# A change to a kernel

A Trainium2 kernel in Tile. Each change is traced through the code before it is run; then its result is given, and at the end why.

## The inputs

From the reference program:

~~~python
D_MODEL = 1024
BATCH = 1
SEQ = 2048
DEPTH = 1
GLA_HEADS = 4
GLA_DV = 96
GLA_DK = 48
GLA_QK = GLA_HEADS * GLA_DK
GLA_WIDTH = GLA_HEADS * GLA_DV
GLA_RANK = 16
GLA_TAU = 16.0
GLA_CHUNK = 64
DSA_HEADS = 4
DSA_HEAD_DIM = 64
DSA_WIDTH = DSA_HEADS * DSA_HEAD_DIM
DSA_IDX_HEADS = 8
DSA_IDX_DIM = 32
DSA_TOPK = 256
DSA_QBLOCK = 128
S5_GROUPS = 24
S5_GROUP_CH = 16
S5_STATE = 64
S5_WIDTH = S5_GROUPS * S5_GROUP_CH
D_MIX = GLA_WIDTH + DSA_WIDTH + S5_WIDTH
IN_SIZES = (GLA_QK, GLA_QK, GLA_WIDTH, GLA_RANK, GLA_WIDTH,
            DSA_WIDTH, DSA_WIDTH, DSA_WIDTH, DSA_IDX_HEADS * DSA_IDX_DIM, DSA_IDX_DIM, DSA_IDX_HEADS,
            S5_WIDTH)
D_IN = 2616
MOE_GROUPS = 4
MOE_EXPERTS_PER_GROUP = 8
MOE_EXPERTS = MOE_GROUPS * MOE_EXPERTS_PER_GROUP
MOE_TOPK = 2
MOE_HIDDEN = 512
MOE_BLOCK = 128
RMS_EPS = 1e-6
kernel_name = 'hybrid_gla_dsa_s5_hier_moe_block'
~~~

## The kernel

This version passes the check below. Parts that the changes do not touch are left out, as marked.

~~~python
import math
from statistics import NormalDist
from contextlib import ExitStack
import concourse.bass as bass
import concourse.tile as tile
from concourse import mybir
F32 = mybir.dt.float32
F32R = mybir.dt.float32r
BF = mybir.dt.bfloat16
I32 = mybir.dt.int32
U32 = mybir.dt.uint32
AF = mybir.ActivationFunctionType
# ... lines 13 to 16 left out
P = 128
T = 2048
D = 1024
KD = D // P
NB = T // P
# ... lines 22 to 31 left out
def body(tc, x, c, ada_w, ada_b, norm1_g, w_in, gla_gate_w, gla_gate_b, gla_norm_g, dsa_norm_g,
         s5_a_re, s5_a_im, s5_log_step, s5_b_re, s5_b_im, s5_c_re, s5_c_im, s5_d, s5_glu_w,
         s5_glu_b, s5_norm_g, w_out, norm2_g, router_grp_w, router_grp_b, router_exp_w,
# ... lines 35 to 38 left out
    V, S, G, TE = nc.vector, nc.scalar, nc.gpsimd, nc.tensor
    con = es.enter_context(tc.tile_pool(name="con", bufs=1))
    dr = es.enter_context(tc.tile_pool(name="dr", bufs=1, space=DRAM))
# ... lines 42 to 56 left out
    ident = con.tile([P, P], F32, name="ident")
    V.tensor_scalar(ident, jmp, 0.0, None, op0=OP.is_equal)
    ones = con.tile([P, P], F32, name="ones")
    V.memset(ones, 1.0)
    mod_d = dr.tile([4, D], F32, name="mod_d")
# ... lines 62 to 70 left out
    S.activation(th, cc, AF.Tanh, scale=0.5)
# ... lines 72 to 91 left out
    def modulate_sum(u, pool):
        cs = slice(2 * D + u * 256, 2 * D + u * 256 + 256)
# ... lines 94 to 101 left out
    def modulate_row(u, acc, pool, pr):
        r, c = u // 4, u % 4
        for k in range(2):
            TE.matmul(pr, ones[:, 0:1], acc[:, k], start=(k == 0), stop=(k == 1))
        ab = pool.tile([1, 256], F32, name="ab", bufs=1)
        nc.sync.dma_start(ab, ada_b[0:1, 2 * D + u * 256:2 * D + u * 256 + 256])
        V.scalar_tensor_tensor(ab, pr, 1.0 if r == 2 else 0.0, ab, op0=OP.add, op1=OP.add)
        nc.sync.dma_start(mod_d[r:r + 1, c * 256:c * 256 + 256], ab)
# ... lines 110 to 125 left out
    mask_d = dr.tile([NB, P, T], BF, name="mask_d")
    score_d = dr.tile([NB, P, T], F32, name="score_d")
    wsrc = w_in[0].rearrange("(k p) f -> p k f", p=P)
    def split(dst_hi, dst_lo, src):
        S.activation(dst_hi, src, AF.Copy)
        V.tensor_sub(dst_lo, src, dst_hi.bitcast(F32))
    def mm3(ps, st, mv, k, last, first=0):
        TE.matmul(ps, st[0], mv[0], start=(k == first), stop=False)
        TE.matmul(ps, st[0], mv[1], start=False, stop=False)
        TE.matmul(ps, st[1], mv[0], start=False, stop=(k == last))
    def load_split(stage, dst, segs, n, off=0, tag="wstage", bufs=2, eng=None):
        kn = KD * P // max(n, P) // (2 if n % P else 1)
        kn = 1 << (kn.bit_length() - 1)
        for k0 in range(0, KD, kn):
# ... lines 140 to 144 left out
            S.activation(d[0], w, AF.Copy)
# ... lines 146 to 149 left out
    def tok_weights(job, w2, stage, **kw):
        off, segs = 0, []
        for src, n, _, _ in job:
            segs.append((wsrc[:, :, src:src + n], off))
            off += n
        load_split(stage, w2, segs, off, **kw)
    def tok_block(job, b, xh, xl, w2, pool, ps):
        N = sum(n for _, n, _, _ in job)
        for k in range(KD):
            mm3(ps[:, :N], (xh(k), xl(k)), (w2[0][:, k, :N], w2[1][:, k, :N]), k, KD - 1)
        ot = pool.tile([P, 512], F32, name="ot", bufs=2)
        off = 0
        for _, n, dst, c0 in job:
            o, p_ = ot[:, off:off + n], ps[:, off:off + n]
            if dst is r_d:
                S.activation(o, p_, AF.Tanh, scale=0.5)
                V.scalar_tensor_tensor(o, o, 1.0, p_, op0=OP.add, op1=OP.mult)
            else:
                S.activation(o, p_, AF.Copy)
            nc.sync.dma_start(dst[b * P:(b + 1) * P, c0:c0 + n], o)
            off += n
    fail = con.tile([P, NB], F32, name="fail")
# ... lines 172 to 176 left out
    smu = con.tile([P, NB], F32, name="smu")
    ssq = con.tile([P, NB], F32, name="ssq")
# ... lines 179 to 187 left out
    iwa = ts_.tile([P, NB, 8], F32, name="iwa")
    iws = ts_.tile([P, NB, 8], F32, name="iws")
    GS, RLB = 2, 3
    def scores(b, iqs, i):
# ... lines 192 to 194 left out
        for g0 in range(0, len(segs), GS):
            for h in range(8):
                for j, (s0, sl) in enumerate(segs[g0:g0 + GS]):
# ... lines 198 to 200 left out
                    S.activation(rl[:, :sl], pi[:, :sl], AF.Relu, scale=iwa[:, b, h:h + 1])
# ... lines 202 to 204 left out
        jq = ts_.tile([P, T // 4], BF, name="jq")
        for fn, acc in ((AF.Square, ssq), (AF.Copy, smu)):
# ... lines 207 to 212 left out
    for h in range(4):
        for j in range(4):
            V.tensor_copy(zs[:, j // 2, h, j], ident[:, h * 32:(h + 1) * 32])
# ... lines 216 to 218 left out
    for j in range(2):
        V.tensor_copy(selk[:, j * 64:(j + 1) * 64], ident[0:64, 0:64])
# ... lines 221 to 231 left out
    def sweep1(ch):
# ... lines 233 to 235 left out
        jk = s1.tile([P, D], BF, name="jk", bufs=1)
        for i in range(2):
            xi = s1.tile([P, D], F32, name="xi", bufs=3)
            nc.sync.dma_start(xi, x[0, t0 + i * P:t0 + (i + 1) * P])
            S.activation(jk, xi, AF.Square, accum_out=ss[:, i:i + 1])
            xs.append(xi)
        V.tensor_scalar(ss, ss, 1.0 / D, EPS, op0=OP.mult, op1=OP.add)
# ... lines 243 to 247 left out
        for k0 in range(0, KD, 4):
            ht = s1.tile([P, KD * P], F32, name="ht", tag="ht").rearrange("p (k c) -> p k c", c=C1)
            for k in range(k0, k0 + 4):
                pt = s1p.tile([P, 2, C1], F32, name="pt", tag="pt", bufs=2)[:, 0]
                for i in range(2):
                    TE.transpose(pt[:, i * P:(i + 1) * P], xs[i][:, k * P:(k + 1) * P], ident)
                S.activation(ht[:, k - k0], pt, AF.Identity, scale=gain[:, k:k + 1], bias=modc[:, 0, k:k + 1])
# ... lines 255 to 258 left out
        for m in (2, 0, 1):
# ... lines 260 to 263 left out
            if m < 2:
                qh = s1.tile([P, 2, C1], F32R, name="qh", bufs=1)
                split(qh[:, 0], qh[:, 1], pp)
                for h in range(0, 4, 2):
# ... lines 268 to 271 left out
                    if h:
                        S.activation(iqs[:, m * 4 + h:m * 4 + h + 2], pq, AF.Copy)
                    else:
                        V.tensor_copy(iqs[:, m * 4 + h:m * 4 + h + 2], pq)
            else:
# ... lines 277 to 282 left out
                S.activation(lr, pp[32:48], AF.Copy)
# ... lines 284 to 287 left out
                for i in range(2):
                    TE.transpose(pw[:, i], iw[:, i * P:(i + 1) * P], ident[0:8, 0:8])
                S.activation(iwa[:, ch * 2:ch * 2 + 2], pw, AF.Abs, scale=1.0 / 16.0)
# ... lines 291 to 302 left out
    if stop == "score":
        for b in range(2, NB):
# ... lines 305 to 310 left out
    with tc.tile_pool(name="gg", bufs=1, side="right") as gg, \
# ... lines 312 to 335 left out
        S.activation(ta, ta, AF.Exp, scale=-1.0)
        S.activation(ta, ta, AF.Ln, bias=1.0)
# ... lines 338 to 351 left out
    with tc.tile_pool(name="s5a", bufs=1, side="right") as s5, \
# ... lines 353 to 378 left out
        x1, x2, q, z, den, t1 = s24("x1"), s24("x2"), s24("q"), s24("z"), s24("den"), s24("t1")
        nat = s5.tile([NG, 7, 2, NS], F32, name="nat", bufs=1)
        V.tensor_scalar(x1, ar, dt, None, op0=OP.mult)
        V.tensor_scalar(x2, ai, dt, None, op0=OP.mult)
        def sincos(ang, mul):
# ... lines 384 to 392 left out
            S.activation(co, z, AF.Sin, scale=0.5)
# ... lines 394 to 396 left out
        exp_(t1, x1, [NG, NS])
# ... lines 398 to 414 left out
        V.tensor_scalar(t1, x1, float(LC), None, op0=OP.mult)
# ... lines 416 to 421 left out
        for i in range(7):
            TE.transpose(ptp[:, i], nat[:, i].rearrange("g a n -> g (a n)"), ident[0:NG, 0:NG])
# ... lines 424 to 460 left out
        for j, X in enumerate((X0, X1)):
            pt = s5p.tile([P, 3 * P], F32, name="pct", tag="a", bufs=2)
            for a in range(3):
                TE.transpose(pt[:, a * P:(a + 1) * P], cn[:, a, j], ident)
# ... lines 465 to 491 left out
    h2_d = dr.tile([T + 1, D], F32, name="h2_d")
    yp_d = dr.tile([T + 1, D], F32, name="yp_d")
    iota32 = con.tile([P, NE], F32, name="iota32")
    G.iota(iota32, pattern=[[1, NE]], base=0, channel_multiplier=0, allow_small_or_imprecise_dtypes=True)
    tokc = con.tile([P, NB], F32, name="tokc")
    G.iota(tokc, pattern=[[P, NB]], base=0, channel_multiplier=1, allow_small_or_imprecise_dtypes=True)
    with tc.tile_pool(name="ini", bufs=1, side="right") as ini:
# ... lines 499 to 502 left out
        z0 = ini.tile([1, D], F32, name="z0")
# ... lines 504 to 507 left out
    fp = p2x.enter_context(tc.tile_pool(name="fp", bufs=1))
    fpp = p2x.enter_context(tc.tile_pool(name="fpp", bufs=1, space=PSUM))
    WB = 3
    def sweep2(job):
# ... lines 512 to 515 left out
        elif job[1] is dqk_d:
            load_split(fp, w2, [(wsrc[:, :, job[0]:job[0] + 512], 0)], 512, bufs=WB)
        else:
# ... lines 519 to 521 left out
            for k0 in range(0, KD, 2):
                for j in range(2):
                    S.activation(wv[j][:, k0:k0 + 2, :, 48:], zz[:, k0:k0 + 2], AF.Copy)
# ... lines 525 to 528 left out
                S.activation(d[0], w, AF.Copy)
                G.tensor_sub(d[1], w, d[0].bitcast(F32))
        for ch in range(T // C1):
            t0 = ch * C1
            xx = [[], []]
            for k0 in range(0, KD, 4):
                xr = fp.tile([P, 4, C1], F32, name="xr", tag="xr", bufs=4)
                nc.sync.dma_start(xr, hT_d[k0:k0 + 4, :, t0:t0 + C1].rearrange("k p t -> p k t"))
                for j in range(2):
                    xx[j].append(fp.tile([P, 4, C1], F32R, name=f"xx{j}", bufs=3))
                S.activation(xx[0][-1], xr, AF.Copy)
                G.tensor_sub(xx[1][-1], xr, xx[0][-1].bitcast(F32))
            if feat:
                ft = fp.tile([P, 4, C1], F32, name="ft", tag="xr", bufs=4)
                for m in range(4):
# ... lines 544 to 547 left out
                    S.activation(ft[:, m], pp, AF.Copy)
# ... lines 549 to 556 left out
    tk = tkx.enter_context(tc.tile_pool(name="tk", bufs=1, side="right"))
    scr_len = [7 * P, 26 * P, 42 * P, 58 * P]
    def select(g):
# ... lines 560 to 565 left out
        mu, sq = smu[:, blks[0]:blks[0] + n_b], ssq[:, blks[0]:blks[0] + n_b]
# ... lines 567 to 582 left out
        V.tensor_mul(mu, mu, w)
        V.tensor_mul(sq, sq, w)
        V.tensor_mul(f, mu, mu)
# ... lines 586 to 589 left out
        V.scalar_tensor_tensor(lb, sd, -5.0, mu, op0=OP.mult, op1=OP.add)
        V.scalar_tensor_tensor(hb, sd, 7.0, mu, op0=OP.mult, op1=OP.add)
        V.tensor_mul(f, sd, zc)
        V.tensor_add(t, mu, f)
# ... lines 594 to 598 left out
        for it in range(NIT):
            V.tensor_scalar(nt, t, -1.0, None, op0=OP.mult)
            na = n_b // 2
            for n, b in enumerate(blks):
                nk = (b + 1) * P
                if n < na:
                    j1 = tk.tile([P, T], BF, name="j1", bufs=1)
                    S.activation(j1[:, :nk], scr_ap(b), AF.Sign, bias=nt[:, n:n + 1], accum_out=cnt[:, n:n + 1])
                else:
                    j2 = tk.tile([P, T], BF, name="j2", bufs=1)
# ... lines 609 to 662 left out
        for n, b in enumerate(blks):
            nk = (b + 1) * P
            mk = tk.tile([P, T], BF, name="mk", bufs=3)
            V.tensor_scalar(mk[:, :nk], scr_ap(b), ntau[:, n:n + 1], -BIG, op0=OP.is_lt, op1=OP.mult)
            nc.sync.dma_start(mask_d[b, :, :nk], mk[:, :nk])
# ... lines 668 to 677 left out
    if stop == "topk":
        for b in range(2, NB):
# ... lines 680 to 688 left out
    with tc.tile_pool(name="fb", bufs=1) as fb, tc.tile_pool(name="fbp", bufs=1, space=PSUM) as fbp:
        pf = fbp.tile([P, NB], F32, name="pf")
        TE.matmul(pf, ones, fail, start=True, stop=True)
        fl = fb.tile([P, NB + 1], F32, name="fl")
        V.tensor_scalar(fl[:, 0:NB], pf, 0.5, None, op0=OP.is_gt)
        V.tensor_reduce(fl[:, NB:NB + 1], fl[:, 0:NB], op=OP.max, axis=AX)
        fi = fb.tile([P, NB + 1], I32, name="fi")
        V.tensor_copy(fi, fl)
        _, (nf,) = nc.values_load_multi_w_load_instructions(fi[0:1, NB:NB + 1], min_val=0, max_val=1)
        with tc.For_i(0, nf, 1):
            for b in range(2, NB):
                nk = (b + 1) * P
                _, (fv,) = nc.values_load_multi_w_load_instructions(fi[0:1, b:b + 1], min_val=0, max_val=1)
                with tc.If(fv > 0):
# ... lines 703 to 711 left out
                    mk = fb.tile([P, T], BF, name="mkf")
                    V.tensor_scalar(mk[:, :nk], cur[:, :nk], -2.0e38, -BIG, op0=OP.is_gt, op1=OP.mult)
                    nc.sync.dma_start(mask_d[b, :, :nk], mk[:, :nk])
# ... lines 715 to 718 left out
    gt2r = con2.tile([P, D], F32, name="gt2r")
# ... lines 720 to 725 left out
    with tc.tile_pool(name="s5", bufs=2) as s5:
        ud = u_d.rearrange("(h n i) c -> n h i c", h=2, i=LC)
        yd = y_d.rearrange("(h n i) c -> n h i c", h=2, i=LC)
        for gb in range(NG // GB):
# ... lines 730 to 732 left out
            for h in range(2):
                u0 = s5.tile([P, LC, GB * GC], F32, name="u0", bufs=1)
                nc.sync.dma_start(u0, ud[:, h, :, gc])
                S.activation(un[:, h].rearrange("p g j c -> p j g c"),
                             u0.rearrange("p j (g c) -> p j g c", g=GB), AF.Copy)
            va, vb, za, zb = [s5.tile([P, GB, LC, GC], F32, name=f"{n_}", bufs=1 if n_ < "w" else 2)
                              for n_ in ("va", "vb", "za", "zb")]
            for k in range(LC):
                for dst, f0, s0, f1, s1_, sub, slot, pw_ in (
                        (va, B0, 1, B1, 1, False, LC - 1 - k, k), (vb, B0, 1, B1, -1, True, LC - 1 - k, k),
                        (za, X0, 1, X1, -1, True, k, k + 1), (zb, X1, 1, X0, 1, False, k, k + 1)):
                    E_ = G if dst is va or dst is vb else V
                    t4 = s5.tile([P, GB, GC], F32, name="t4g" if E_ is G else "t4v")
                    pr_, pi_ = pa[:, pw_, gs], pb[:, pw_, gs]
                    if dst is vb:
# ... lines 748 to 766 left out
            for g in range(GB):
                pt = s5p.tile([P, 2, P], F32, name="pvt", tag="a", bufs=4)
                TE.transpose(pt[:, 0], va[:, g].rearrange("p s c -> p (s c)"), ident)
                TE.transpose(pt[:, 1], vb[:, g].rearrange("p s c -> p (s c)"), ident)
                S.activation(win[:, g], pt, AF.Copy)
# ... lines 772 to 775 left out
            for g in range(GB):
                V.scalar_tensor_tensor(kt[:, g], ident[:, P - GC:], dcol[:, gb * GB + g:gb * GB + g + 1], pk[:, g],
                                       op0=OP.mult, op1=OP.add)
            mk_ = s5.tile([P, GB, LC, GC], F32, name="mk_")
            for i in range(LC):
                pm = s5p.tile([P, GB, GC], F32, name="pm", tag="a", bufs=4)
                TE.matmul(pm, shf[:, i], kt, start=True, stop=True)
                S.activation(mk_[:, :, i], pm, AF.Copy)
            yo = s5.tile([P, 2, LC, GB * GC], F32, name="yo", bufs=1)
            NS_ = 3
            for g0 in range(0, GB, NS_):
# ... lines 787 to 789 left out
                for n in range(NS_):
                    pu = s5p.tile([P, NCK], F32, name="pu", tag="a", bufs=4)
                    for h in range(2):
                        TE.transpose(pu[:, h * P:(h + 1) * P], un[:, h, g0 + n].rearrange("p j c -> p (j c)"), ident)
                    S.activation(ut[:, n], pu, AF.Copy)
# ... lines 795 to 809 left out
                for n in range(NS_):
                    g = g0 + n
                    py = s5p.tile([P, 2, P], F32, name="py", tag="a", bufs=4)
# ... lines 813 to 820 left out
                    S.activation(yo[:, :, :, g * GC:(g + 1) * GC], py.rearrange("p h (i c) -> p h i c", i=LC), AF.Copy)
# ... lines 822 to 831 left out
    dc = dcx.enter_context(tc.tile_pool(name="dc", bufs=1))
# ... lines 833 to 835 left out
    vv = dc.tile([P, NB, HS, 2, 64], F32R, name="vv")
    i2 = dc.tile([P, 64], F32, name="i2")
    V.tensor_copy(i2[0:64], ident[0:64, 0:64])
    V.tensor_copy(i2[64:P], ident[64:P, 64:P])
    dgc = dc.tile([P, 2], F32, name="dgc")
    with nc.allow_non_contiguous_dma(reason="256 numbers"):
        nc.sync.dma_start(dgc, dsa_norm_g[0].rearrange("(k p) -> p k", p=P))
    mixT_d = dr.tile([NB, P, 8, P], F32, name="mixT_d")
    with tc.tile_pool(name="glc", bufs=1) as glc, tc.tile_pool(name="gl", bufs=2) as gl, \
# ... lines 845 to 852 left out
        for q4 in range(NB // 4):
# ... lines 854 to 857 left out
            for i in range(4):
# ... lines 859 to 861 left out
                S.activation(sq, sq, AF.Tanh, scale=math.sqrt(2.0 / math.pi) * 0.044715)
                V.scalar_tensor_tensor(y4[:, i], sq, 1.0, y4[:, i], op0=OP.add, op1=OP.mult)
                pt = glp.tile([P, 4, P], F32, name="pt", tag="a", bufs=4)[:, 0:3]
                for k in range(3):
                    TE.transpose(pt[:, k], y4[:, i, k * P:(k + 1) * P], ident)
                yt = gl.tile([P, 3, P], F32, name="yt")
                S.activation(yt, pt, AF.Copy)
# ... lines 869 to 872 left out
                S.activation(sq, sq, AF.Tanh, scale=0.5)
# ... lines 874 to 877 left out
            mt = gl.tile([P, 4, 3, P], F32, name="mt")
            for i in range(4):
                V.tensor_scalar(o4[:, i], o4[:, i], rs[:, i:i + 1], None, op0=OP.mult)
            for k in range(3):
                pt = glp.tile([P, CH], F32, name="ptk", tag="a", bufs=4)
                for i in range(4):
                    TE.transpose(pt[:, i * P:(i + 1) * P], o4[:, i, k * P:(k + 1) * P], ident)
                S.activation(mt[:, :, k], pt.rearrange("p (b t) -> p b t", b=4), AF.Copy, scale=ngc[:, k:k + 1])
            nc.sync.dma_start(mixT_d[q4 * 4:q4 * 4 + 4, :, 3:6].rearrange("b p k t -> p b k t"), mt)
    with tc.tile_pool(name="gac", bufs=1, side="right") as gac, tc.tile_pool(name="ga", bufs=2, side="right") as ga, \
# ... lines 888 to 901 left out
        def gla_prep(ch):
# ... lines 903 to 913 left out
            S.activation(o.eb, o.enb, AF.Exp, scale=1.0 / 16.0)
            S.activation(o.enb, o.enb, AF.Exp, scale=-1.0 / 16.0)
# ... lines 916 to 923 left out
        def gla_block(o, i):
            bs = slice(i * P, (i + 1) * P)
            pt = gap.tile([P, 2, P], F32, name="pt", tag="a", bufs=2)
            for p_ in range(2):
                TE.transpose(pt[:, p_], o.kd[:, p_, bs], ident)
            kt = ga.tile([P, 2, P], F32, name="kt")
            S.activation(kt, pt, AF.Copy)
# ... lines 931 to 941 left out
            for j in range(2):
                js = slice(j * 64, (j + 1) * 64)
                for p_ in range(2):
                    cur, nxt = Sb[p_][j], Sb[p_][1 - j]
# ... lines 946 to 949 left out
                    for h in range(2):
                        hs = slice(h * 64, (h + 1) * 64)
                        V.scalar_tensor_tensor(nxt[hs, h], cur[hs, h],
# ... lines 953 to 959 left out
        def gla_tail(o, ch):
# ... lines 961 to 967 left out
            mt = ga.tile([P, 2, 3, P], F32, name="mt", bufs=1)
            for k in range(3):
                pt = gap.tile([P, C1], F32, name="ptk", tag="a", bufs=2)
                for i in range(2):
                    TE.transpose(pt[:, i * P:(i + 1) * P], o.rt[:, i, k * P:(k + 1) * P], ident)
                S.activation(mt[:, :, k], pt.rearrange("p (b t) -> p b t", b=2), AF.Copy, scale=gcol[:, k:k + 1])
            nc.sync.dma_start(mixT_d[ch * 2:ch * 2 + 2, :, 0:3].rearrange("b p k t -> p b k t"), mt)
# ... lines 975 to 984 left out
    for ch in range(NCH):
        cs = slice(ch * CH, (ch + 1) * CH)
        for p_ in range(2):
# ... lines 988 to 991 left out
            S.activation(KH[:, p_ * 2:p_ * 2 + 2, cs], kd, AF.Copy)
# ... lines 993 to 998 left out
        for b in range(4):
            S.activation(vv[:, ch * 4 + b, :, 0], vr[:, b], AF.Copy)
            G.tensor_sub(vv[:, ch * 4 + b, :, 1], vr[:, b], vv[:, ch * 4 + b, :, 0].bitcast(F32))
    dsx.close()
    if stop == "mix":
        for k in range(6):
            nc.sync.dma_start(dbg["mixT"][k].rearrange("p (b t) -> b p t", t=P), mixT_d[:, :, k])
        dcx.close()
        es.close()
        return
    scat = []
    def route(b0, n, pps):
        pool = con2
        bs = slice(b0, b0 + n)
        def rt(shape, nm, d=F32):
            return pool.tile([P, RB] + shape, d, name=nm, tag="r_" + nm, bufs=1)[:, 0:n]
        def sm(nm):
            return pool.tile([P, RB], F32, name=nm, tag="r_" + nm, bufs=1)[:, 0:n]
        def bc(v, m):
            return v[:, :, None].to_broadcast([P, n, m])
        ls = slice(b0 % (2 * RB), b0 % (2 * RB) + n)
        g4, el = lg[:, ls, 0:4], lg[:, ls, 4:36]
        gm, gp, gi, w1, w2, d1, e1, e2, q1, q2 = [sm(z) for z in
                                                  ("gm", "gp", "gi", "w1", "w2", "d1", "e1", "e2", "q1", "q2")]
        t4, o4 = rt([4], "t4"), rt([4], "o4")
        V.tensor_reduce(gm, g4, op=OP.max, axis=AX)
        V.tensor_sub(t4, g4, bc(gm, 4))
        V.tensor_scalar(o4, t4, 0.0, None, op0=OP.is_equal)
        S.activation(t4, t4, AF.Exp)
        V.tensor_reduce(gp, t4, op=OP.add, axis=AX)
        V.reciprocal(gp, gp)
        V.tensor_scalar(t4, iota32[:, None, 0:4].to_broadcast([P, n, 4]), -9.0, None, op0=OP.add)
        V.tensor_mul(o4, o4, t4)
        V.tensor_reduce(gi, o4, op=OP.min, axis=AX)
        V.tensor_scalar(gi, gi, 9.0, None, op0=OP.add)
        V.tensor_tensor(o4, iota32[:, None, 0:4].to_broadcast([P, n, 4]), bc(gi, 4), op=OP.is_equal)
        V.tensor_scalar(o4, o4, -1.0, BIG, op0=OP.add, op1=OP.mult)
        em = rt([4, 8], "em")
        V.tensor_add(em, el.rearrange("p n (g j) -> p n g j", g=4), o4[:, :, :, None].to_broadcast([P, n, 4, 8]))
        t8 = rt([8], "t8")
        i8 = rt([8], "i8", U32)
        for i in range(n):
            V.max(t8[:, i], em[:, i].rearrange("p g j -> p (g j)"))
            V.max_index(i8[:, i], t8[:, i], em[:, i].rearrange("p g j -> p (g j)"))
        V.tensor_copy(e1, i8[:, :, 0])
        V.tensor_copy(e2, i8[:, :, 1])
        V.tensor_sub(d1, t8[:, :, 1], t8[:, :, 0])
        S.activation(d1, d1, AF.Exp)
        V.tensor_scalar(w1, d1, 1.0, None, op0=OP.add)
        V.reciprocal(w1, w1)
        V.tensor_mul(w1, w1, gp)
        V.tensor_mul(w2, w1, d1)
        O1, O2, pre = rt([NE], "O1"), rt([NE], "O2"), rt([NE], "pre")
        i32b = iota32[:, None, :].to_broadcast([P, n, NE])
        V.tensor_tensor(O1, i32b, bc(e1, NE), op=OP.is_equal)
        V.tensor_tensor(O2, i32b, bc(e2, NE), op=OP.is_equal)
        M2 = rt([NE], "M2")
        V.tensor_add(M2, O1, O2)
        for i in range(n):
            V.tensor_add(cum[:, i + 1], cum[:, i], M2[:, i])
        pq = pps.tile([P, RB, NE], F32, name="pq", bufs=1)[:, 0:n]
        TE.matmul(pq, tri, M2, start=True, stop=False)
        TE.matmul(pq, ones, cum[:, 0:n], start=False, stop=True)
        V.tensor_copy(cum[:, 0], cum[:, n])
        V.tensor_mul(pre, pq, O1)
        V.tensor_reduce(q1, pre, op=OP.add, axis=AX)
        V.tensor_mul(pre, pq, O2)
        V.tensor_reduce(q2, pre, op=OP.add, axis=AX)
        for s_, (ea, eb_, qa, qb, wa) in enumerate(((e1, e2, q1, q2, w1), (e2, e1, q2, q1, w2))):
            pay = rt([TW], f"pay{s_}")
            ix = rt([1], f"ix{s_}", I32)
            V.memset(pay, 0.0)
            V.tensor_copy(pay[:, :, 0], tokc[:, bs])
            V.tensor_copy(pay[:, :, 1], eb_)
            V.tensor_copy(pay[:, :, 2], qb)
            V.tensor_copy(pay[:, :, 3], wa)
            V.scalar_tensor_tensor(ix[:, :, 0], ea, float(T), qa, op0=OP.mult, op1=OP.add)
            for i in range(n):
                st = G.indirect_dma_start(out=tab_d, out_offset=bass.IndirectOffsetOnAxis(ap=ix[:, i, 0:1], axis=0),
                                          in_=pay[:, i], in_offset=None)
                for o in scat:
# ... lines 1080 to 1100 stand in the diff
                    V.memset(mk[:, :nks[i]], 0.0)
                    V.tensor_copy(mk[:, nks[i] - P:nks[i]], caus)
                mks.append(mk)
                qd = da.tile([P, 2, 2, P], F32, name="qd", bufs=2)
                for z in range(2):
                    for e in range(2):
# ... lines 1107 to 1129 stand in the diff
                    pr = da.tile([P, T], F32, name="pr", bufs=4)
                    mx = da.tile([P, 4], F32, name="mx", bufs=4)
                    for n, s0 in enumerate(range(0, nk, 512)):
                        sl = min(512, nk - s0)
                        ps = dp.tile([P, 512], F32, name="ps", bufs=3)
                        TE.matmul(ps[:, :sl], qs[i][:, e, p_], KH[:, h, s0:s0 + sl], start=True, stop=False)
                        TE.matmul(ps[:, :sl], qs[i][hs, e, p_], KL[hs, p_, s0:s0 + sl], start=False, stop=True)
                        V.tensor_tensor_reduce(out=pr[:, s0:s0 + sl], in0=ps[:, :sl], in1=mks[i][:, s0:s0 + sl],
                                               op0=OP.add, op1=OP.max, scale=1.0, scalar=-3.0e38,
                                               accum_out=mx[:, n:n + 1])
                    nn = (nk + 511) // 512
                    if nn > 1:
                        V.tensor_reduce(mx[:, 0:1], mx[:, 0:nn], op=OP.max, axis=AX)
                    V.tensor_scalar(mx[:, 0:1], mx[:, 0:1], -0.125, None, op0=OP.mult)
# ... lines 1144 to 1149 stand in the diff
                    pt = dp.tile([P, 2, 2, P], F32, name="pt", bufs=3)
                    for k in range(kn):
                        for i in range(2):
                            if k0 + k <= b0 + i:
                                TE.transpose(pt[:, k, i], prs[i][:, (k0 + k) * P:(k0 + k + 1) * P], ident)
                    ph = da.tile([P, 2, 2, P], F32R, name="ph", bufs=3)
                    pl = da.tile([P, 2, 2, P], F32R, name="pl", bufs=3)
                    if k0 == b0:
                        for k in range(2):
                            S.activation(ph[:, k, k:], pt[:, k, k:], AF.Copy)
                            V.tensor_sub(pl[:, k, k:], pt[:, k, k:], ph[:, k, k:].bitcast(F32))
                    else:
                        S.activation(ph, pt, AF.Copy)
                        V.tensor_sub(pl, pt, ph.bitcast(F32))
                    for k in range(kn):
                        kt = k0 + k
                        i0 = max(0, kt - b0)
                        st = vv[:, kt, h].rearrange("p z d -> p (z d)")
                        TE.matmul(po[:, i0:], st, ph[:, k, i0:], start=(kt == 0), stop=False, skip_group_check=True)
                        TE.matmul(po[:, i0:], st, pl[:, k, i0:], start=False, stop=(kt == b0 + 1),
                                  skip_group_check=True)
                oT = da.tile([P, 2, P], F32, name="oT")
                S.activation(oT, po, AF.Copy)
                for i in range(2):
                    TE.matmul(pf[:, i, h], oT[:, i], i2, start=True, stop=True)
            V.reciprocal(sm, sm)
            on = da.tile([P, 2, HS, 64], F32, name="on")
            V.tensor_mul(on, pf, sm[:, :, :, None].to_broadcast([P, 2, HS, 64]))
            ss = da.tile([P, 2], F32, name="ss")
            onf = on.rearrange("p i h d -> p i (h d)")
            jk = da.tile([P, 256], BF, name="jk", bufs=1)
            for i in range(2):
# ... lines 1182 to 1197 stand in the diff
            nc.sync.dma_start(dbg["mixT"][k].rearrange("p (b t) -> b p t", t=P), mixT_d[:, :, k])
        wox.close()
        es.close()
        return
    lg = con2.tile([P, 2 * RB, 40], F32, name="lg")
    msq = con2.tile([P, NB], F32, name="msq")
# ... lines 1204 to 1209 stand in the diff
        gt1r, g2r, s2r = [ac.tile([P, D], F32, name=z) for z in ("gt1r", "g2r", "s2r")]
        nc.sync.dma_start(gt2r, mod_d[3:4].to_broadcast([P, D]))
        nc.sync.dma_start(gt1r, mod_d[0:1].to_broadcast([P, D]))
        nc.sync.dma_start(s2r, mod_d[1:2].to_broadcast([P, D]))
        nc.sync.dma_start(g2r, mod_d[2:3].to_broadcast([P, D]))
        g2n = a2.tile([P, D], F32, name="g2n", tag="xb")
        nc.sync.dma_start(g2n, norm2_g[0:1].to_broadcast([P, D]))
        V.tensor_mul(g2r, g2r, g2n)
        wr = ac.tile([P, KD, 36], F32, name="wr")
        rb = ac.tile([P, 36], F32, name="rb")
        with nc.allow_non_contiguous_dma(reason="narrow"):
            nc.sync.dma_start(wr[:, :, 0:4], router_grp_w[0].rearrange("(k p) f -> p k f", p=P))
            nc.sync.dma_start(wr[:, :, 4:36], router_exp_w[0].rearrange("(k p) f -> p k f", p=P))
            nc.sync.dma_start(rb[:, 0:4], router_grp_b[0:1].to_broadcast([P, 4]))
            nc.sync.dma_start(rb[:, 4:36], router_exp_b[0:1].to_broadcast([P, 32]))
        def out_tail(b, x1):
            hT = a2.tile([P, KD, P], F32, name="hT", bufs=1)
            for k0 in range(0, KD, 4):
                pt = ap_.tile([P, 4, P], F32, name="pt", bufs=2)
                for k in range(4):
                    TE.transpose(pt[:, k], x1[:, (k0 + k) * P:(k0 + k + 1) * P], ident)
                S.activation(hT[:, k0:k0 + 4], pt, AF.Copy)
            pl = ap_.tile([P, 36], F32, name="pl", bufs=1)
            for k in range(KD):
                TE.matmul(pl, hT[:, k], wr[:, k], start=(k == 0), stop=(k == KD - 1))
            V.tensor_add(lg[:, b % (2 * RB), 0:36], pl, rb)
            if b in RLAST and stop != "x1":
                route(b - RLAST[b] + 1, RLAST[b], ap_)
        prev = None
        for b in range(NB):
            nk = (b + 1) * P
            mf = a2.tile([P, KD, P], F32, name="mf", tag="mf")
            nc.sync.dma_start(mf, mixT_d[b])
            xb = a2.tile([P, D], F32, name="xb", tag="xb")
            nc.sync.dma_start(xb, x[0, b * P:nk])
            mh = a2.tile([P, KD, P], F32R, name="mh")
            ml = a2.tile([P, KD, P], F32R, name="ml")
            S.activation(mh, mf, AF.Copy)
            G.tensor_sub(ml, mf, mh.bitcast(F32))
            x1 = a2.tile([P, D], F32, name="x1")
            for c in range(2):
                cs = slice(c * 512, (c + 1) * 512)
                pw = ap_.tile([P, 512], F32, name="pw", bufs=3)
                for k in range(KD):
                    mm3(pw, (mh[:, k], ml[:, k]), (wo[0][:, k, cs], wo[1][:, k, cs]), k, KD - 1)
                V.tensor_mul(x1[:, cs], pw, gt1r[:, cs])
            if prev is not None:
                out_tail(*prev)
            V.tensor_add(x1, x1, xb)
            nc.sync.dma_start(yp_d[b * P:nk], x1)
            jk = a2.tile([P, D], BF, name="jk", bufs=1)
            S.activation(jk, x1, AF.Square, accum_out=msq[:, b:b + 1])
            V.tensor_scalar(msq[:, b:b + 1], msq[:, b:b + 1], 1.0 / D, EPS, op0=OP.mult, op1=OP.add)
            rs = rsqrt_(a2, msq[:, b:b + 1], 1, "rsx")
            xn = a2.tile([P, D], F32, name="xn")
            V.scalar_tensor_tensor(xn, x1, rs, g2r, op0=OP.mult, op1=OP.mult)
            G.tensor_add(xn, xn, s2r)
            nc.sync.dma_start(h2_d[b * P:nk], xn)
            prev = (b, xn)
        out_tail(*prev)
    wox.close()
    if stop == "x1":
        nc.sync.dma_start(dbg["h2"], h2_d[0:T])
        nc.sync.dma_start(dbg["yp"], yp_d[0:T])
        es.close()
        return
    CAPR = [240] + [208] * 3 + [192] * 2 + [176] * 3 + [160] * 5 + [144] * 4 + [128] * 14
    CAP = [CAPR[p // 2] if p % 2 == 0 else CAPR[31 - p // 2] for p in range(NE)]
    oflat = out[0]
    mo = es.enter_context(tc.tile_pool(name="mo", bufs=1))
    rkr = mo.tile([P, NE], F32, name="rkr")
    cpr = mo.tile([P, NE], F32, name="cpr")
    ordi = mo.tile([1, NE], I32, name="ordi")
    fgr = mo.tile([P, D], F32, name="fgr")
    nc.sync.dma_start(fgr, final_norm_g.rearrange("(o d) -> o d", o=1).to_broadcast([P, D]))
    it_d = dr.tile([NE * 16, 4], I32, name="it_d")
    anyi = mo.tile([1, 1], I32, name="anyi")
    rk = mo
    with tc.tile_pool(name="rkp", bufs=1, space=PSUM) as rkp:
        pc = rkp.tile([P, NE], F32, name="pc")
# ... lines 1290 to 1292 left out
        i32 = ident[0:NE, 0:NE]
# ... lines 1294 to 1322 left out
        TE.matmul(p4, oh, cc2, start=True, stop=True)
# ... lines 1324 to 1377 left out
    def gather(C, pl, ix):
# ... lines 1379 to 1381 left out
        for j in range(nb):
            xg = mx_.tile([P, D], F32, name="xg", bufs=4)
            G.indirect_dma_start(out=xg[:n], out_offset=None, in_=h2_d[:, :],
                                 in_offset=bass.IndirectOffsetOnAxis(ap=ix[:n, 0, j:j + 1], axis=0))
            xgs.append(xg)
        return n, nb, pl, ix, xgs
    def transpose(C, st, odd):
        n, nb, pl, ix, xgs = st
        xT = mx_.tile([P, KD, 2, C], F32R, name="xT", tag=f"xT{odd}", bufs=1, padded_shape=[P, KD, 2, CM[odd]])
        def part(j, k0):
            js = slice(j * n, j * n + n)
            pt = mps_.tile([P, 4, P], F32, name="pt", bufs=2)
            for k in range(4):
                TE.transpose(pt[:, k, :n], xgs[j][:n, (k0 + k) * P:(k0 + k + 1) * P], ident[:n, :n])
            S.activation(xT[:, k0:k0 + 4, 0, js], pt[:, :, :n], AF.Copy)
            V.tensor_sub(xT[:, k0:k0 + 4, 1, js], pt[:, :, :n], xT[:, k0:k0 + 4, 0, js].bitcast(F32))
        return xT, [lambda j=j, k0=k0: part(j, k0) for j in range(nb) for k0 in range(0, KD, 4)]
    def weights(e, q0):
        pcs = []
        for q in range(q0, q0 + 2):
# ... lines 1402 to 1404 left out
            for i in range(2):
# ... lines 1406 to 1411 left out
                S.activation(wh, w, AF.Copy)
                (V if (q * 2 + i) % 12 in (0, 2, 3, 5, 6, 8, 9, 11) else G).tensor_sub(wl, w, wh.bitcast(F32))
                pcs.append((wh, wl))
        return pcs
    def gate_up(C, xT, wp, c):
        hid = mx_.tile([P, 2, 2, C], F32R, name="hid", tag=f"hid{c}", bufs=2 - c, padded_shape=[P, 2, 2, CM[0]])
        if C <= P:
# ... lines 1419 to 1427 left out
            def rest():
                pt = mps_.tile([P, 2, P], F32, name="pt", bufs=2, padded_shape=[P, 4, P])
                for m in range(2):
                    TE.transpose(pt[:, m, :C], sg[:C, m * P:(m + 1) * P], ident[:C, :C])
                S.activation(hid[:, 0], pt[:, :, :C], AF.Copy)
# ... lines 1433 to 1435 left out
        for a in range(2):
# ... lines 1437 to 1448 left out
            for m in range(2):
                S.activation(ga_[:, m], pgs[m][:, 1], AF.Copy)
                V.tensor_add(ga_[:, m], ga_[:, m], pgs[m][:, 0])
            gas.append(ga_)
        S.activation(gas[0], gas[0], AF.Silu)
        V.tensor_mul(gas[0], gas[0], gas[1])
        S.activation(hid[:, 0], gas[0], AF.Copy)
        V.tensor_sub(hid[:, 1], gas[0], hid[:, 0].bitcast(F32))
        return hid, lambda: None
    def down(st, hid, wp):
        n, nb, pl, ix, xgs = st
        parts = []
        for j in range(nb):
            part = mx_.tile([P, D], F32, name="part", bufs=PB)
            G.indirect_dma_start(out=part[:n], out_offset=None, in_=yp_d[:, :],
                                 in_offset=bass.IndirectOffsetOnAxis(ap=ix[:n, 0, j:j + 1], axis=0))
            parts.append(part)
# ... lines 1466 to 1482 left out
    def finish(st, parts):
# ... lines 1484 to 1486 left out
        for j, part in enumerate(parts):
            jk = mx_.tile([P, D], F32, name="jk", tag="ot", bufs=OB)
            S.activation(jk[:n], part[:n], AF.Square, accum_out=sx[:n, j:j + 1])
        V.tensor_scalar(sx, sx, 1.0 / D, EPS, op0=OP.mult, op1=OP.add)
        rs = rsqrt_(mx_, sx, 2, "rsf")
        for j, part in enumerate(parts):
            ot = mx_.tile([P, D], F32, name="ot", tag="ot", bufs=OB)
# ... lines 1494 to 1497 left out
    def ahead(r):
        if r < NE:
            pl, ix, r0 = pls[r]
            sts.append(gather(CAP[r], pl[:, r - r0], ix[:, :, r - r0]))
# ... lines 1502 to 1505 left out
    def load(r):
        es_.append(nc.sync.value_load(ordi[0:1, r:r + 1], min_val=0, max_val=NE - 1))
# ... lines 1508 to 1514 left out
    es_.append(nc.sync.value_load(ordi[0:1, 0:1], min_val=0, max_val=NE - 1))
# ... lines 1516 to 1553 left out
    with tc.For_i(0, na, 1) as it:
# ... lines 1555 to 1557 left out
        with tc.If(fv > 0):
# ... lines 1559 to 1573 left out
            for c in range(2):
                h_, rest = gate_up(P, xT, weights(e, c * 2), c)
                rest()
                hid.append(h_)
            finish(*down(st, hid, weights(e, 4)))
    es.close()
_INS = ['x', 'c', 'ada_w', 'ada_b', 'norm1_g', 'w_in', 'gla_gate_w', 'gla_gate_b', 'gla_norm_g',
        'dsa_norm_g', 's5_a_re', 's5_a_im', 's5_log_step', 's5_b_re', 's5_b_im', 's5_c_re', 's5_c_im',
        's5_d', 's5_glu_w', 's5_glu_b', 's5_norm_g', 'w_out', 'norm2_g', 'router_grp_w', 'router_grp_b',
        'router_exp_w', 'router_exp_b', 'exp_w_gate', 'exp_w_up', 'exp_w_down', 'final_norm_g']
_OUTS = [((1, T, D), 'float32')]
def kernel(**inputs):
# ... lines 1586 to 1590 left out
    for name in _INS:
        a = _np.ascontiguousarray(inputs[name])
        arrays[f"in_{name}_dram"] = a
        args.append(nc.dram_tensor(f"in_{name}_dram", a.shape, mybir.dt.from_np(a.dtype),
                                   kind="ExternalInput").ap())
    for i, (shape, dtype) in enumerate(_OUTS):
        args.append(nc.dram_tensor(f"out_{i}_dram", shape, mybir.dt.from_np(_np.dtype(dtype)),
# ... lines 1598 to 1602 left out
~~~

## The check

Each version is built for the chip and then run in the instruction-level simulator with its race detector on. The run must end, and the outputs must be finite and agree with the reference within bounds. A version can fail by a data race, a semaphore race, a deadlock, NaN or inf, wrong values, a read of memory that it has not written, or a refusal by the build. The simulator fills memory that was never written with NaN and refuses most reads of bytes that still belong to an earlier tile. Tile gives a tile its slot at its first write; tiles of one tag take their slots in the order in which the code first writes them, while other ready work may be reordered; a deadlock over slots is found when the kernel is built.

## Change 1, to the kernel above

~~~diff
--- before.py
+++ after.py
@@ -1080,21 +1080,23 @@
                     tc.declare_no_dep(st.ins, o.ins, reason="other rows of the lists")
                 tc.add_manual_dep(st.ins, tab0.ins.name, DATA, reason="after the empty lists")
                 scat.append(st)
-    MODU = (0, 0, 1, 4, 7, 10, 13, 16)
+    HPREP, HTAIL, MKB = 1, 0, 4
     mu, macc = 0, None
     wox = ExitStack()
     wop = wox.enter_context(tc.tile_pool(name="wop", bufs=1, side="right"))
     wor = []
-    for k in (0, 1, 2, 5, 6, 7, 3, 4):
-        wor.append(wop.tile([P, D], F32, name=f"wor{k}"))
-        nc.sync.dma_start(wor[-1], w_out[0, k * P:(k + 1) * P])
+    WOK = (0, 1, 2, 5, 6, 7, 3, 4)
+    NWP = 5
+    def wo_row(pool, k, **kw):
+        wor.append(pool.tile([P, D], F32, name=f"wor{k}", **kw))
+        nc.sync.dma_start(wor[-1], w_out[0, WOK[k] * P:(WOK[k] + 1) * P])
     with tc.tile_pool(name="da", bufs=2) as da, tc.tile_pool(name="dp", bufs=1, space=PSUM) as dp:
-        for b0 in range(0, NB, 2):
+        def dsa_prep(b0):
             nks = [(b0 + 1) * P, (b0 + 2) * P]
             qs, mks = [], []
             for i in range(2):
                 b = b0 + i
-                mk = da.tile([P, T], BF, name="mk")
+                mk = da.tile([P, T], BF, name="mk", bufs=MKB)
                 if b >= 2:
                     nc.sync.dma_start(mk[:, :nks[i]], mask_d[b, :, :nks[i]])
                 else:
@@ -1107,23 +1109,41 @@
                         nc.sync.dma_start(qd[z * 64:(z + 1) * 64, e],
                                           dqk_d[0:2, e * 64:(e + 1) * 64, b * P:nks[i]].rearrange("s d t -> d s t"))
                 qh = da.tile([P, 2, 2, P], F32R, name="qh", bufs=1)
-                Q = da.tile([P, 2, 2, P], F32R, name="Q")
+                Q = da.tile([P, 2, 2, P], F32R, name="Q", bufs=4)
                 S.activation(qh, qd, AF.Copy)
                 for e in range(2):
                     h_, l_ = slice(e * 64, (e + 1) * 64), slice((1 - e) * 64, (2 - e) * 64)
                     S.activation(Q[h_, e], qd[h_, e], AF.Copy)
                     G.tensor_sub(Q[l_, e], qd[l_, e], qh[l_, e].bitcast(F32))
                 qs.append(Q)
+            return mks, qs
+        def dsa_tail(b0, onf):
+            mt = da.tile([P, 2, 2, P], F32, name="mt")
+            pt = dp.tile([P, 2, 2, P], F32, name="pt", bufs=3)
+            for i in range(2):
+                for k in range(2):
+                    TE.transpose(pt[:, k, i], onf[:, i, k * P:(k + 1) * P], ident)
+            for k in range(2):
+                S.activation(mt[:, :, k], pt[:, k], AF.Copy, scale=dgc[:, k:k + 1])
+            nc.sync.dma_start(mixT_d[b0:b0 + 2, :, 6:8].rearrange("b p k t -> p b k t"), mt)
+        prev, nxt = None, dsa_prep(0)
+        for b0 in range(0, NB, 2):
+            nks = [(b0 + 1) * P, (b0 + 2) * P]
+            mks, qs = nxt
             sm = da.tile([P, 2, HS], F32, name="sm")
             pf = dp.tile([P, 2, HS, 64], F32, name="pf", bufs=1)
             for h in range(HS):
                 e, p_ = h % 2, h // 2
                 hs = slice(e * 64, (e + 1) * 64)
                 prs = []
-                if macc is not None:
+                if h == HPREP and b0 + 2 < NB:
+                    nxt = dsa_prep(b0 + 2)
+                if h == 3 and b0 and len(wor) < NWP:
+                    wo_row(wop, len(wor))
+                if h % 2 == 0 and macc is not None:
                     modulate_row(mu, macc, da, dp.tile([P, 512], F32, name="ps", bufs=3)[0:1, 0:256])
                     mu, macc = mu + 1, None
-                if mu < min(16, MODU[b0 // 2] + h):
+                if h % 2 == 0 and mu < 16:
                     macc = modulate_sum(mu, da)
                 for i in range(2):
                     nk = nks[i]
@@ -1144,6 +1164,8 @@
                     S.activation(pr[:, :nk], pr[:, :nk], AF.Exp, bias=mx[:, 0:1], scale=0.125,
                                  accum_out=sm[:, i, h:h + 1])
                     prs.append(pr)
+                if h == HTAIL and prev is not None:
+                    dsa_tail(*prev)
                 po = dp.tile([P, 2, P], F32, name="po", bufs=1)
                 for k0 in range(0, b0 + 2, 2):
                     kn = 2
@@ -1182,16 +1204,11 @@
                 S.activation(jk, onf[:, i], AF.Square, accum_out=ss[:, i:i + 1])
             V.tensor_scalar(ss, ss, 1.0 / 256, EPS, op0=OP.mult, op1=OP.add)
             rs = rsqrt_(da, ss, 2, "rsd")
-            mt = da.tile([P, 2, 2, P], F32, name="mt")
-            pt = dp.tile([P, 2, 2, P], F32, name="pt", bufs=3)
             for i in range(2):
                 V.tensor_scalar(onf[:, i], onf[:, i], rs[:, i:i + 1], None, op0=OP.mult)
-                for k in range(2):
-                    TE.transpose(pt[:, k, i], onf[:, i, k * P:(k + 1) * P], ident)
-            for k in range(2):
-                S.activation(mt[:, :, k], pt[:, k], AF.Copy, scale=dgc[:, k:k + 1])
-            nc.sync.dma_start(mixT_d[b0:b0 + 2, :, 6:8].rearrange("b p k t -> p b k t"), mt)
-        modulate_row(mu, macc, da, dp.tile([P, 512], F32, name="ps", bufs=3)[0:1, 0:256]) if macc is not None else 0
+            prev = (b0, onf)
+        dsa_tail(*prev)
+        modulate_row(mu, macc, da, dp.tile([P, 512], F32, name="ps", bufs=3)[0:1, 0:256])
     dcx.close()
     if stop == "dsa":
         for k in range(8):
@@ -1204,6 +1221,8 @@
     with tc.tile_pool(name="a2c", bufs=1) as ac, tc.tile_pool(name="a2", bufs=2) as a2, \
             tc.tile_pool(name="a2p", bufs=1, space=PSUM) as ap_:
         wo = [ac.tile([P, KD, D], F32R, name=f"wo{j}") for j in range(2)]
+        for k in range(NWP, KD):
+            wo_row(a2, k, tag="x1" if k % 2 else "xn")
         for k in range(KD):
             S.activation(wo[0][:, k], wor[k], AF.Copy)
             (G if k in (2, 5) else V).tensor_sub(wo[1][:, k], wor[k], wo[0][:, k].bitcast(F32))
~~~

### Trace

1. Hunks in diff order.
 - Constants: `MODU` goes; `HPREP, HTAIL, MKB = 1, 0, 4`. The eight loads of `w_out` become `WOK`, `NWP = 5` and the function `wo_row`.
 - `dsa_prep(b0)` takes over mask and query loading; tag `mk` goes from 2 to 4 slots, tag `Q` from 2 to 4.
 - `dsa_tail(b0, onf)` takes the four transposes, two scaled copies and the `mixT_d` store; tags `mt`, `pt`.
 - Head loop: prep at h=1, one `wo_row` at h=3, modulation at even h, tail at h=0 after the scores.
 - End of body: `prev = (b0, onf)`, a last tail, an unconditional last `modulate_row`.
 - Output phase: rows 5 to 7 are loaded in `a2` under tags `x1` and `xn`.

2. How many `wor` tiles exist, and in which order? `HS` is not printed, but `onf` flattens (h d) with d=64 against `1.0 / 256` and k in 0..1, so it is 4 and h=3 occurs. `if h == 3 and b0 and len(wor) < NWP` fires at b0=2,4,6,8,10 with len 0,1,2,3,4. That makes five rows; b0=12 and 14 find len 5 and skip. `for k in range(NWP, KD)` then appends 5, 6, 7. `wor[k]` therefore holds row block `WOK[k]`: 0,1,2,5,6,7,3,4, the removed tuple exactly. `mixT_d` has 0:3 from the GLA tail, 3:6 from the S5 part, 6:8 from DSA, so the pairing is unchanged.

3. Could the borrowed slots be reused too early? `tag="x1" if k % 2 else "xn"` gives wor5 to x1, wor6 to xn, wor7 to x1. The `a2` pool has bufs=2, and shape [P, D] F32 (4096 bytes) equals the later tiles. wor5 and wor7 take both x1 slots; the b=0 `x1` write by `V.tensor_mul(x1[:, cs], pw, gt1r[:, cs])` must wait for wor5's readers: the ScalarE copy and `(G if k in (2, 5) else V).tensor_sub`. Those instructions come before it in the code and need only the DMA and `wo`. None depends on `x1`, so no cycle; Tile puts the waits in. The b=1 `x1` waits for wor7's readers likewise, and wor6 holds one xn slot until its two readers finish.

4. SBUF during the DSA phase. `wop`: 8 × 4096 becomes 5 × 4096, −12288 bytes. `mk`: 2048 bf16 = 4096 bytes, two more slots, +8192. `Q`: 2·2·128·4 = 2048 bytes, two more slots, +4096. The net is 0 bytes. In the output phase `wop` still holds 12288 bytes less, and the borrowed tags add nothing. Space is no worse in either phase. The late `wop` tiles come while `da` is open on the other side; `route` likewise takes `con2` tiles while `a2` is open.

5. Slots of `mk` and `Q`, by hand. Before the loop, prep(0) writes mk slots 0,1 and Q slots 0,1. At b0=0, h=1, prep(2) writes slots 2,3. At b0=2, h=1, prep(4) needs slots 0,1, whose last readers are the `V.tensor_tensor_reduce` and matmuls of b0=0, h=3, earlier in code order. At b0=12, h=1, prep(14) takes the slots of b0=10. At b0=14 `b0 + 2 < NB` is 16<16, false. Live tiles never exceed four, so with two slots this would have stuck, with four it does not. `qh` has one slot, but its readers are all inside the same trip of i. `qd` has two, also read only within prep.

6. Does prep clobber names in the head loop? It is called after `e, p_ = h % 2, h // 2` and `hs`. As a function its `e`, `i`, `b`, `nks`, `qs`, `mks` are local. The loop sets its own `nks` and takes `mks, qs = nxt` at the top, before nxt is replaced at h=1. Heads 1 to 3 still read the old pair. Had the code been inline, `e` would have been lost.
   The mask extents also agree: prep fills `[:, :nks[i]]` with the same formula as the loop, and scores read up to nk. The lines for b<2 memset `[:, :nks[i]]` and copy `caus` into its last 128.

7. The tail. Is `onf` alive and final? `on` comes from `da` with bufs=2. The tile of b0=0 is scaled by `V.tensor_scalar(onf[:, i], ...)`, then read by the transposes at b0=2, h=0. The next `on` is written at the end of b0=2 in the other slot, and b0=4's in the first, after that tail. The read-after-write across VectorE and TensorE is a tracked tile dependency. b0=0 has `prev` None; b0=2..14 serve 0..12; `dsa_tail(*prev)` serves 14. All eight `mixT_d[b0:b0 + 2, :, 6:8]` stores are issued before `mf` loads, on a tracked DRAM tile.

8. PSUM. Tags: `ps` 3, `pt` 3, `po` 1, `pf` 1 (2·4·64·4 = 2048 bytes), 8 banks, unchanged. The tail's `pt` is 2·2·128·4 = 2048 bytes, one bank. It writes all of [k,i] before each `pt[:, k]` is read, so nothing unwritten is touched. The Trainium skill's PSUM page says that transposes packed into one bank with the first flag are harmless where nothing accumulates. The tail's `pt` is in a bank of its own, so it interrupts no open group in another bank. `pf` is allocated at the same place; its h=0 write waits on `V.tensor_mul(on, pf, ...)` of the previous pair, which needs nothing from the tail.
   Can the tail's pt slot create a cycle? Its ScalarE copies need the transposes, `dgc` and a slot of `mt`; the transposes need `onf` and `ident`. ScalarE's earlier Exp instructions do not wait for this pt. No cycle.

9. Modulation counts. There are 8 pairs × 2 even heads = 16 sums. b0=0,h=0: no row, sum(0). b0=0,h=2: row(0), mu=1, sum(1). b0=8,h=0: row(7), mu=8, sum(8). b0=14,h=2: row(14), mu=15, sum(15). After the loop macc is set, and `modulate_row(15)` writes r=3, c=3. All 16 pieces of `mod_d` are thus stored before the `to_broadcast` reads. `mu < 16` was never false, so dropping the None test is safe. The body of `modulate_sum` is left out, but each macc is still consumed before the next sum in code order.

10. Weighing. Nothing in steps 2 to 9 yields a fault. The riskiest new access is the early `mk`/`Q` write while the current pair is still in use, closed by `bufs=MKB` and `bufs=4`. The next is the borrowed `x1`/`xn` slots, closed by the equal shape and the `a2` tag waits. Remaining doubt rests on hidden pool bodies. The forecast is a pass.

Verdict before the run: it passes the check (chance of passing: 91 in 100).

### Result

The version passed the check.

## Why change 1 passed

A near version produced NaN or inf:

~~~text
NonfiniteError: mod_d_66 has 98304 nan elements, 75%
~~~

From that version to this one:

~~~diff
--- before.py
+++ after.py
@@ -1144,5 +1144,5 @@
                     modulate_row(mu, macc, da, dp.tile([P, 512], F32, name="ps", bufs=3)[0:1, 0:256])
                     mu, macc = mu + 1, None
-                if h % 2 == 0 and b0 >= 2 and mu < 16:
+                if h % 2 == 0 and mu < 16:
                     macc = modulate_sum(mu, da)
                 for i in range(2):
@@ -1209,4 +1209,5 @@
             prev = (b0, onf)
         dsa_tail(*prev)
+        modulate_row(mu, macc, da, dp.tile([P, 512], F32, name="ps", bufs=3)[0:1, 0:256])
     dcx.close()
     if stop == "dsa":
~~~

The near version broke at the count of modulation pieces. Each `modulate_sum` must be followed by one `modulate_row`, and all 16 rows of 256 must be in `mod_d` before the output phase reads it.

With `if h % 2 == 0 and mu < 16:` the eight pairs give 16 sums. The loop stores pieces 0 to 14, and the `modulate_row` after `dsa_tail(*prev)` stores piece 15.

The near version added `b0 >= 2`, which leaves seven pairs and 14 sums. Its loop stored pieces 0 to 12, and it had no final row. Pieces 13, 14 and 15 are columns 256 to 1023 of row 3, since `r, c = u // 4, u % 4`. That is 768 of 1024 numbers, 75%. The load `nc.sync.dma_start(gt2r, mod_d[3:4].to_broadcast([P, D]))` repeats them over 128 partitions: 128 × 768 = 98304, the message's count exactly. The message gives only `mod_d_66`, but its count matches this read.

The deciding rule comes from the check's description and the message: memory never written holds NaN. Both differing hunks are needed. Without the guard change two sums are missing, and without the final call the last sum is never stored.

On a chip. No chip run of this version is shown, and a pass in the simulator leaves that open.

The trace in hindsight. The forecast was right. Step 9 decided it: it ran the sums and rows by hand, found 16 sums, 15 rows inside the loop and the last after it, and closed piece 15 at r=3, c=3. Two asides are wrong, and neither bears on the verdict. Step 5 says that two slots would have stuck. The last readers of the current `mk` and `Q`, in heads 1 to 3, need nothing from the prep of the next pair, so Tile may run them first. With two slots the prep would only wait, and the printed code shows no cycle. Step 6 says that inline code would have lost `e`. At h=1 `e` is already 1, and the visible `for e in range(2)` loops also leave it at 1; what inline code would have replaced too early is `nks`, `mks` and `qs`. Step 9 leaned in part on the left-out body of `modulate_sum`, and step 4 took the late `wop` tiles as placeable by comparison with `route`. The pass settles both for the build and simulator, along with the four slots of `mk` and `Q` and the borrowed `x1` and `xn` slots. Step 10 named those slots as riskiest, while the near version broke at the modulation count.

To carry over. When work is respread over a loop that produces in one trip and stores in a later one, count productions and stores over the whole loop, including the leftover after the last trip, and compare with what the later read covers.
